# A change to a kernel

A Trainium2 kernel in raw Bass. Each change is traced through the code before it is run; then its result is given, and at the end why.

## The inputs

From the reference program:

~~~python
D_MODEL = 1024
BATCH = 1
SEQ = 512
DEPTH = 2
N_A_LAYERS = DEPTH // 2
N_B_LAYERS = DEPTH - N_A_LAYERS
D_FF = 4 * D_MODEL
NORM_EPS = 1e-6
CHUNK = 128
SGU_WIDTH = D_MODEL
SGU_GROUPS = 8
SGU_GROUP_DIM = SGU_WIDTH // SGU_GROUPS
N_HEADS = 16
N_KV_HEADS = 4
HEADS_PER_GROUP = N_HEADS // N_KV_HEADS
HEAD_DIM = D_MODEL // N_HEADS
CMP_BLOCK = 32
CMP_STRIDE = 16
CMP_HIDDEN = 4 * HEAD_DIM
SEL_BLOCK = 64
N_SELECT = 16
WINDOW = 512
Q_BLOCK = 16
N_BRANCH = 3
FORCE_SCORE = 1e4
DEPTH_2 = 1
D_MIX = D_MODEL
SB_HEADS = 8
SB_HEAD_DIM = 64
SB_WIDTH = SB_HEADS * SB_HEAD_DIM
DF_HEADS = 4
DF_HEAD_DIM = 64
DF_V_DIM = 2 * DF_HEAD_DIM
DF_QK_WIDTH = DF_HEADS * 2 * DF_HEAD_DIM
DF_WIDTH = DF_HEADS * DF_V_DIM
IN_COLS = 4 * SB_WIDTH + 2 * DF_QK_WIDTH + 2 * DF_WIDTH
BLOCK_Q = 128
EPS = 1e-6
_drawn_inputs = setup_inputs
def setup_inputs(seed=0):
    out = dict(first_inputs(seed))
    for name, value in second_inputs(seed + 1).items():
        if name != "x":
            out[name + "_2"] = value
    return out
def setup_inputs(seed=0):
    import zlib
    import numpy as np
    out = dict(_drawn_inputs(seed))
    spreads = {}
    factors = {'a_ln_b': 3.959,
     'cmp_b1': 6.476,
     'cmp_b2': 3.415,
     'norm_g_2': 8.0,
     'b_ada_2': 8.0,
     'q_norm_g_2': 8.0,
     'k_norm_g_2': 8.0,
     'lambda_q1_2': 4.761,
     'lambda_k1_2': 8.0,
     'lambda_q2_2': 64.0,
     'lambda_k2_2': 64.0,
     'subln_g_2': 36.606}
    for name, (base, spread) in spreads.items():
        noise = np.random.default_rng([zlib.crc32(name.encode()), seed]).standard_normal(out[name].shape)
        drawn = base * np.exp(spread * noise) if base else spread * noise
        out[name] = __import__('jax').numpy.asarray(drawn.astype(out[name].dtype))
    for name, factor in factors.items():
        out[name] = (out[name] * factor).astype(out[name].dtype)
    return out
~~~

## The kernel

This version passes the check below. Parts that the changes do not touch are left out, as marked.

~~~python
import math
import numpy as np
import concourse.bass as bass
from concourse import mybir
F32 = mybir.dt.float32
F32R = mybir.dt.float32r
BF16 = mybir.dt.bfloat16
ALU = mybir.AluOpType
ACT = mybir.ActivationFunctionType
AX_X = mybir.AxisListType.X
RADD = bass.bass_isa.ReduceOp.add
P = 128
T, D = 512, 1024
TT = T // P
# ... lines 15 to 20 left out
HEADS, GROUPS, HD = 16, 4, 64
# ... lines 22 to 51 left out
    return sum(a for a, _ in FREED[:group]), sum(d for _, d in FREED[:group])
def program(nc, x, c, ada_w, ada_b, norm_g, a_w_in, a_ln_g, a_ln_b, a_w_s, a_b_s, a_w_out, kv_ada_w,
# ... lines 54 to 57 left out
    def at(name, shape, dt, offset):
        return nc.alloc_sbuf_tensor_at(name, shape, dt, offset=offset)
# ... lines 60 to 63 left out
    X, _ = sb("X", [P, TT, D])
    Y, o_y = sb("Y", [P, TT, D])
    HTh, o_ht = sb("HTh", [P, KT, T], F32R)
    HTl, o_htl = sb("HTl", [P, KT, T], F32R)
    HIDh, o_hid = sb("HIDh", [P, KT, T], F32R)
    HIDl, o_hidl = sb("HIDl", [P, KT, T], F32R)
    RAW, o_raw = sb("RAW", [P, 4, 2048])
    WL = at("WL", [P, 4, 2048], F32R, o_raw)
    WH, o_w = sb("WH", [P, 4, 2048], F32R)
    MRAW, o_mraw = sb("MRAW", [P, 2, 4, 512])
    MACC, o_macc = sb("MACC", [P, 512])
    MROW, _ = sb("MROW", [P, 512])
    GB, _ = sb("GB", [P, 2, 512])
    GATE, o_gate = sb("GATE", [P, 3, D])
    RB, o_rb = sb("RB", [P, 2, 512])
    SQ, _ = sb("SQ", [P, 2, 512])
    IDENT, _ = sb("IDENT", [P, P])
    C1, _ = sb("C1", [P, PAR1])
    C02, _ = sb("C02", [P, P + PAR2])
    MCOL, _ = sb("MCOL", [P, P])
    AB, _ = sb("AB", [P, 2, 8])
    AB2, _ = sb("AB2", [P, 2, 8])
    SCT, _ = sb("SCT", [P, 2, 8])
    CS, _ = sb("CS", [P, 8])
    ST, _ = sb("ST", [P, 3, 8])
    EPST, _ = sb("EPST", [P, 1])
    GT, o_gt = sb("GT", [P, TT, GROUPS * 4 * 3])
    SM, _ = sb("SM", [P, 48])
    NS, _ = sb("NS", [P, 2, TT])
    ONES, _ = sb("ONES", [P, 1])
    assert top[0] <= nc.sbuf_usable_end, (top[0], nc.sbuf_usable_end)
    PR1 = at("PR1", [PAR1, P], F32, o_gate)
    PR0 = at("PR0", [P, P], F32, o_gate + 512)
    PR2 = at("PR2", [PAR2, P], F32, o_gate + 1024)
    XR = at("XR", [P, 4, T], F32, o_y)
    M3 = [at("M3a", [P, 4, 512], F32, o_w + 24576), at("M3b", [P, 4, 512], F32, o_y + 8192)]
    UT = at("UT", [P, KT, T], F32, o_y)
# ... lines 101 to 106 left out
    BS = at("BS", [P, 8, P], F32, o_gate + 2 * 4096)
    RQ = at("RQ", [P, 4, 256], F32, o_rb)
    E2 = at("E2", [P, 2, KT, 256], F32, o_y)
    QT = at("QT", [P, KT, T], F32, o_y)
    GROW = at("GROW", [48, T], F32, o_rb + 4096)
    KDh = at("KDh", [P, 2, GROUPS, T], F32R, o_ht)
    KDl = at("KDl", [P, 2, GROUPS, T], F32R, o_ht + 16384)
    VT = at("VT", [P, 2, TT, GROUPS * HD], F32, o_macc)
    R = at("R", [P, 2, GROUPS, T // 2], F32, o_rb)
    CW1 = [at("CW1k", [P, 16, 256], F32, o_mraw), at("CW1v", [P, 16, 256], F32, o_hid)]
    RP = at("RP", [P, 2, 2, 8, GROUPS, CMP], F32, o_hid + 16384)
    w_at = [o_w]
    def scratch(name, shape, dt=F32):
        t = at(name, shape, dt, w_at[0])
        w_at[0] += -(-int(np.prod(shape[1:])) * 4 // 32) * 32
        assert w_at[0] <= o_w + 32768
        return t
    QS = scratch("QS", [P, 4, T], F32R)
    PB = at("PB", [P, 4, 512], F32, o_rb)
# ... lines 126 to 130 left out
    HC = scratch("HC", [P, 2, GROUPS * CMP])
    W2K, W2V = scratch("W2K", [P, 2, 2, HD]), scratch("W2V", [P, 2, HD])
    B2V = scratch("B2V", [CMP, HD])
    assert w_at[0] <= o_w + 24576
    w_at[0] = o_w + 24576
    OM, OA = scratch("OM", [P, 2, 6 * HD]), scratch("OA", [P, 2, P])
    second = [at(n, [P, 4, T], F32, o) for n, o in (
        ("SQT", o_hid), ("SKT", o_hid + 8192), ("SV", o_hid + 16384), ("SG", o_hid + 24576),
# ... lines 139 to 150 stand in the diff
    MB = at("MB", [P, 512], F32R, o_gate + 4096)
    SID = at("SID", [P, 2, P], F32R, o_gate + 6144)
    MBF = at("MBF", [P, 512], F32, o_gate + 7168)
    FQ = at("FQ", [P, 2, T], F32, o_macc + 4096)
    DB = at("DB", [P, 4, 512], F32, o_ht)
    DT = at("DT", [P, 2, 512], F32, o_htl)
    DO = at("DO", [P, 4, 512], F32, o_hid + 16384)
    DF = at("DF", [P, 2, 512], F32, o_hid + 24576)
    PS = nc.alloc_psum_tensor("PS", [P, 8, 512], F32)
    def sem(name):
        return nc.alloc_semaphore(name)
    par1_in, par_in, ws_in, ln_in, bs_in = (sem(n) for n in ("par1_in", "par_in", "ws_in", "ln_in", "bs_in"))
    x_in = [sem(f"x_in{tt}") for tt in range(TT)]
    pool_c, ones_c = sem("pool_consts"), sem("ones")
    w_in = [sem(f"w_in{s}") for s in range(4)]
    w_hi, w_lo, w_used = sem("w_hi"), sem("w_lo"), sem("w_used")
    m_in = [sem("m_in0"), sem("m_in1")]
    m3_in, w_first = [sem("m3_in0"), sem("m3_in1")], sem("w_first")
    m_acc, m_red, m_c, m_post, gb_in = (sem(n) for n in ("m_acc", "m_red", "m_c", "m_post", "gb_in"))
    full, ev_a, ev_d = sem("full"), sem("ev_a"), sem("ev_d")
    tile_hi, tile_rdy = sem("tile_hi"), sem("tile_rdy")
    cols, act_c, coef = sem("cols"), sem("act_c"), sem("coef")
    n_sq, n_sd, n_rs, n_y, n_x, n_xn, n_full = (sem(n) for n in (
        "n_sq", "n_sd", "n_rs", "n_y", "n_x", "n_xn", "n_full"))
    coef0, x_raw, x_ev = sem("first_coefs"), sem("x_raw"), sem("x_scaled")
    mix_t, mix_w, mix_b, mix_e, mix_cr = (sem("mix_" + n) for n in (
        "turned", "weights", "bias", "bias_moved", "bias_ready"))
    relu_rdy, relu_sq = sem("relu_rdy"), sem("relu_sq")
    n_s1, n_bi, n_g1, n_ev, n_e2, t2_hi, t2_rdy = (sem(n) for n in (
        "n_first_sum", "n_first_bias", "n_first_gated", "n_turned", "n_turned2", "tile2_hi", "tile2_rdy"))
    ln_st, ln_sd, ln_v, mix_c = sem("ln_st"), sem("ln_sd"), sem("ln_v"), sem("mix_c")
    cw0_in = sem("cw0_in")
    cw_in, rp_c, hc_f, hc_r, kc_f, kc_r = (sem(n) for n in (
        "cw_in", "rp_c", "hc_full", "hc_rdy", "kc_full", "kc_rdy"))
    k_hi, k_lo, kc_full32 = sem("k_hi"), sem("k_lo"), sem("kc_full32")
    a_sh, a_st, a_sc, a_mx, a_nm, a_ex, a_rc, a_t, a_pta, a_ptd, a_pv = (sem("nsa_" + n) for n in (
        "staged_hi", "staged", "scores", "max", "negmax", "exp", "coef", "turned", "pt_act", "pt_dve", "pv"))
# ... lines 188 to 195 stand in the diff
        "slope", "staged_a", "staged_b", "scores", "negmax", "exp", "recip", "diff", "turned", "pt", "pv", "out"))
    d_sq, d_ss, d_sd, d_rs, d_on, d_ot, d_f = (sem("d_o_" + n) for n in (
        "sq", "ss", "sd", "rs", "on", "turned", "gated"))
    pool_passed, sync_passed = sem("pool_passed"), sem("sync_passed")
    out_rdy, out_done = sem("out_rdy"), sem("out_done")
    def cols_of(w, at_, n=512):
        return w.rearrange("(k p) n -> p k n", p=P)[:, :, bass.ds(at_, n)]
    ada = [ada_w[layer] for layer in range(2)]
# ... lines 204 to 216 left out
    SB_HEADS = 8
    def sync_program(sp):
        n = Count()
        def half_weight(w, col, u):
            src = w.rearrange("(k p) n -> p k n", p=P)[:, bass.ds(4 * (u % 2), 4), bass.ds(col, 512)]
            sp.dma_start(RAW[:, u, :].rearrange("p (k n) -> p k n", k=4), src).then_inc(w_in[u], 16)
        def weight(w, col, cols_=512, rows=0, between=None):
            for h in range(2):
                u = 2 * n.chunk + h
                if u >= 4 and h == 0:
                    sp.wait_ge(w_used, n.chunk - 1)
                elif u >= 4:
                    sp.wait_ge(full, 4 * CHUNK_GROUP[n.chunk - 2] + 4)
                src = w.rearrange("(k p) n -> p k n", p=P)[:, bass.ds(rows + 4 * h, 4), bass.ds(col, cols_)]
                dst = RAW[:, u % 4, 0:4 * cols_].rearrange("p (k n) -> p k n", k=4)
                sp.dma_start(dst, src).then_inc(w_in[u % 4], 16)
# ... lines 233 to 235 left out
        def mod(which, chunk, gate=None, meanwhile=(None, None)):
            m = n.mod
            w, b = mod_src[which]
            src = cols_of(w, chunk * 512)
            for h in range(2):
                if m == 4:
                    sp.wait_ge(m_acc, 20 + 4 * h)
                elif m >= 1:
                    sp.wait_ge(m_acc, 8 * m + 4 * h - 4)
                sp.dma_start(MRAW[:, h], src[:, 4 * h:4 * h + 4, :]).then_inc(m_in[h], 16)
                if meanwhile[h] is not None:
                    load_x(meanwhile[h])
            if gate is not None:
                g_row, g_col = gate
                if m >= 1:
                    sp.wait_ge(m_post, m)
                sp.dma_start(GB[:, 0, :], b[None, bass.ds(chunk * 512, 512)].to_broadcast([P, 512])
                             ).then_inc(gb_in, 32 if g_row is None else 16)
                if g_row is not None:
                    sp.dma_start(GB[:, 1, :], g_row[None, bass.ds(g_col, 512)].to_broadcast([P, 512])
# ... lines 256 to 258 left out
        def rows(dst, at_, src):
            k = src.shape[0]
            sp.dma_start(dst[at_:at_ + k, :], src).then_inc(par1_in if dst is PR1 else par_in, 16)
        def load_x(tt):
            sp.dma_start(X[:, tt, :], x[0, tt * P:(tt + 1) * P, :]).then_inc(x_in[tt], 16)
# ... lines 264 to 276 left out
        for half in range(2):
            s = slice(HD * half, HD * half + HD)
            sp.dma_start(PR2[Q_B2:Q_B2 + 1, s], cmp_b2[0:1, :]).then_inc(par_in, 16)
            sp.dma_start(PR2[Q_QG:Q_QG + 1, s], q_norm_g_2).then_inc(par_in, 16)
            sp.dma_start(PR2[Q_KG:Q_KG + 1, s], k_norm_g_2).then_inc(par_in, 16)
# ... lines 282 to 286 left out
        sp.dma_start(WSR[:], a_w_s[0].rearrange("g t s -> t g s")).then_inc(ws_in, 16)
        sp.dma_start(LNB[:], a_ln_b.to_broadcast([P, D])).then_inc(ln_in, 16)
        half_weight(a_w_in[0], D + 512, 2)
        mod(0, 3)
        for h in range(2):
            sp.dma_start(M3[h][:], cols_of(ada[0], 512)[:, 4 * h:4 * h + 4, :]).then_inc(m3_in[h], 16)
# ... lines 293 to 336 left out
        sp.wait_ge(m_acc, 8 * n.mod)
        sp.dma_start(CW1[0][:], cmp_w1[0].rearrange("(m p) n -> p m n", p=P)).then_inc(cw0_in, 16)
        weight(b_w_out[0], 0)
        g = group_of["compress"]
        sp.wait_ge(full, 4 * g)
        sp.dma_start(CW1[1][:], cmp_w1[1].rearrange("(m p) n -> p m n", p=P)).then_inc(cw_in, 16)
        for half in range(2):
            sp.dma_start(W2K[:, :, half, :], cmp_w2[0].rearrange("(k p) d -> p k d", p=P)).then_inc(cw_in, 16)
        sp.dma_start(W2V[:], cmp_w2[1].rearrange("(k p) d -> p k d", p=P)).then_inc(cw_in, 16)
        sp.dma_start(B2V[:], cmp_b2[1:2, :].to_broadcast([CMP, HD])).then_inc(cw_in, 16)
        weight(b_w_out[0], 512)
        ff_weight(1, 0, [])
        sp.wait_ge(a_om, GROUPS * BLOCKS)
# ... lines 350 to 353 left out
        sp.wait_ge(m_red, n.mod)
        for i, v in enumerate((lambda_q1_2, lambda_q2_2, lambda_k1_2, lambda_k2_2)):
            sp.dma_start(LAM[:, i, :], v.to_broadcast([P, HD])).then_inc(lam_in, 16)
# ... lines 357 to 360 left out
        for i in range(2):
            for tt in range(TT):
                c_ = slice(512 * i, 512 * i + 512)
                sp.wait_ge(out_rdy, TT * i + tt + 1)
                sp.dma_start(out[0, tt * P:(tt + 1) * P, c_], X[:, tt, c_]).then_inc(out_done, 16)
        sp.wait_ge(out_done, 16 * 2 * TT)
    def pool_program(pool):
# ... lines 368 to 375 left out
        pool.memset(IDENT[:], 0.0).then_inc(pool_c, 1)
        pool.memset(EPST[:], EPS).then_inc(pool_c, 1)
        pool.memset(ONES[:], 1.0).then_inc(ones_c, 1)
        pool.wait_ge(pool_c, 2)
        pool.affine_select(out=IDENT[:], in_=IDENT[:], compare_op=ALU.not_equal, fill=1.0, base=0,
                           pattern=[[-1, P]], channel_multiplier=1).then_inc(pool_c, 1)
        pool.wait_ge(ws_in, 16)
        pool.affine_select(out=WSR[:], in_=WSR[:], compare_op=ALU.is_ge, fill=0.0, base=0,
                           pattern=[[0, 8], [-1, P]], channel_multiplier=1).then_inc(pool_c, 1)
# ... lines 385 to 388 left out
        pool.tensor_tensor(flat(MIXC[:]), flat(MIXC[:]), flat(BS[:]), ALU.add).then_inc(mix_cr, 1)
        for _ in range(6):
            mod()
        for _ in range(18):
            mod()
        pool.wait_ge(full, 4 * group_of["compress"])
        pool.memset(MD[:], 0.0).then_inc(pool_c, 1)
        pool.memset(MCM[:], 0.0).then_inc(pool_c, 1)
        pool.memset(IDB[:], 0.0).then_inc(pool_c, 1)
        pool.memset(KCF[:], 0.0).then_inc(pool_c, 1)
        pool.wait_ge(pool_c, 8)
        pool.affine_select(out=MD[:], in_=MD[:], compare_op=ALU.is_ge, fill=NEG, base=0,
                           pattern=[[-1, P]], channel_multiplier=1).then_inc(pool_c, 1)
        pool.affine_select(out=MCM[:], in_=MCM[:], compare_op=ALU.is_ge, fill=NEG, base=-(CMP_BLOCK - 1),
                           pattern=[[P, TT], [-CMP_STRIDE, CMP]], channel_multiplier=1).then_inc(pool_c, 1)
        pool.affine_select(out=IDB[:], in_=IDB[:], compare_op=ALU.not_equal, fill=1.0, base=0,
                           pattern=[[-1, P]], channel_multiplier=1).then_inc(pool_c, 1)
        def stage_hi(j, tile, done):
            for e in range(2):
                s = slice(HD * e, HD * e + HD)
                if e:
                    pool.wait_ge(a_sh, done + 1)
                    pool.sem_inc(pool_passed, 1)
                pool.tensor_copy(QS[s, 2 * j + e:2 * j + e + 1, :], QT[s, bass.ds(tile, 1), :]).then_inc(a_sh, 1)
        def stage_lo(j, tile, done):
            for e in range(2):
                s, o = slice(HD * e, HD * e + HD), slice(HD * (1 - e), HD * (1 - e) + HD)
                q = slice(2 * j + e, 2 * j + e + 1)
                pool.wait_ge(*((a_st, done + 1) if e else (a_sh, done + 2)))
                pool.sem_inc(pool_passed, 1)
                pool.tensor_tensor(QS[o, q, :], QT[s, bass.ds(tile, 1), :], QS[s, q, :].bitcast(F32),
                                   ALU.subtract).then_inc(a_st, 1)
        pool.wait_ge(ev_a, freed(33)[0])
        pool.wait_ge(pool_c, 11)
# ... lines 423 to 425 left out
        with pool.Fori(0, GROUPS) as g:
            for b in range(BLOCKS):
# ... lines 428 to 430 left out
                pool.tensor_tensor(oa, om[:, 0:P], om[:, P:2 * P], ALU.add).then_inc(a_o1, 1)
                pool.wait_ge(a_o1, g * BLOCKS + (b + 1))
                pool.sem_inc(pool_passed, 1)
                pool.tensor_tensor(oa, oa, om[:, 2 * P:3 * P], ALU.add).then_inc(a_oa, 1)
# ... lines 435 to 442 left out
                    pool.wait_ge(a_st, g * 4 + 4)
                elif b == 4:
                    stage_hi(0, (2 * g + 2) % KT, g * 4 + 4)
                    pool.wait_ge(a_sh, g * 4 + 6)
                elif b == 5:
                    stage_lo(0, (2 * g + 2) % KT, g * 4 + 4)
                    pool.wait_ge(a_st, g * 4 + 6)
# ... lines 450 to 461 stand in the diff
        pool.affine_select(out=IDS[:], in_=IDS[:], compare_op=ALU.not_equal, fill=1.0, base=0,
                           pattern=[[-1, P]], channel_multiplier=1).then_inc(pool_c, 1)
        pool.iota(MBF[:], pattern=[[1, 512]], base=-384, channel_multiplier=-1,
                  allow_small_or_imprecise_dtypes=True).then_inc(pool_c, 1)
        for h in range(DF_HEADS):
            pool.memset(SLP[:, h:h + 1], 2.0 ** (-8.0 * (h + 1) / DF_HEADS)).then_inc(pool_c, 1)
        pool.wait_ge(pool_c, 23)
        pool.affine_select(out=MBF[:], in_=MBF[:], compare_op=ALU.is_ge, fill=NEG, base=384,
                           pattern=[[-1, 512]], channel_multiplier=1).then_inc(pool_c, 1)
# ... lines 471 to 479 stand in the diff
        pool.wait_ge(ev_a, freed(61)[0])
        for h in range(SB_HEADS):
            e, j = h % 2, h // 2
            s = slice(HD * e, HD * e + HD)
            if h >= 2:
                pool.wait_ge(z_z, 2 * h - 2)
            pool.tensor_copy(ZK[s, e, :], SKT[s, j, :]).then_inc(z_sk, 1)
        def stage_df(half, head, done):
            staged = (d_sa, d_sb)[half]
            for e in range(2):
                s, c_ = slice(HD * e, HD * e + HD), slice(256 * half, 256 * half + 256)
                pool.tensor_copy(FQ[s, e:e + 1, c_], DQ[s, bass.ds(head, 1), c_]).then_inc(staged, 1)
                pool.wait_ge(staged, done * 3 + (1 + e))
                pool.sem_inc(pool_passed, 1)
            pool.tensor_copy(SLP[:, 4 + half:5 + half], SLP[:, bass.ds(head, 1)]).then_inc(d_sl, 1)
            pool.wait_ge(d_sl, done * 2 + (1 + half))
            pool.sem_inc(pool_passed, 1)
# ... lines 497 to 502 stand in the diff
        pool.wait_ge(dn_n, 4)
        with pool.Fori(0, DF_HEADS) as h:
            for half in range(2):
                pool.wait_ge(d_sc, h * 8 + (4 + 4 * half))
                pool.sem_inc(pool_passed, 1)
                stage_df(half, (h + 1) % DF_HEADS, h + 1)
    BLOCKS = 8
# ... lines 510 to 534 left out
    SB_BANK, SB_COL, SB_AT = (0, 1, 0, 2), (0, 0, P, 0), (0, 512, P, 768)
    SB_PART = ((0, 768, 0), (768, 1280, 1024))
    def jobs(post):
        return [("P", 0), ("P", 1), ("N", 0), ("P", 2), ("N", 1), ("P", 3), ("N", 2), ("N", 3)] if post \
            else [("N", tt) for tt in range(TT)]
    def act_program(act):
# ... lines 541 to 544 left out
        def hi(u):
            act.wait_ge(w_in[u % 4], 16 * (u // 4 + 1))
            act.activation(WH[:, wslot(u), 0:width(u)], RAW[:, u % 4, 0:width(u)], ACT.Copy).then_inc(w_hi, 1)
        def split_next():
            hi(2 * n.chunk + 2)
            hi(2 * n.chunk + 3)
# ... lines 551 to 560 left out
        def squares(src, total, done):
            act.activation(junk[:, 0:src.shape[1]], src, ACT.Square, accum_out=total).then_inc(done, 1)
# ... lines 563 to 565 left out
        def scaled(k, src, done):
            if k >= 2:
                act.wait_ge(tile_rdy, k - 1)
            act.activation(RB[:, k % 2, :], src, ACT.Identity, scale=AB[:, 0, k:k + 1],
                           bias=AB[:, 1, k:k + 1]).then_inc(done, 1)
        def head():
# ... lines 572 to 578 left out
            hi(0)
# ... lines 580 to 583 left out
            hi(2)
            for k in range(4):
                act.wait_ge(full, 8 + k + 1)
                act.activation(XR[:, k, :], PS[:, k, :], ACT.Copy).then_inc(x_raw, 1)
# ... lines 588 to 604 left out
        def norm(from_psum, second=False):
# ... lines 606 to 619 left out
            def part(tt):
# ... lines 621 to 679 left out
        def to(dst, func=ACT.Copy, scale=1.0):
# ... lines 681 to 696 left out
        for k in range(KT):
            act.wait_ge(mix_c, 2 * k + 2)
            act.activation(HIDh[:, k, :], UT[:, k, :], ACT.Copy).then_inc(tile_hi, 1)
# ... lines 700 to 732 left out
        def queries(b, ps):
            if b == 0:
                act.wait_ge(t2_rdy, 16)
            act.activation(QT[:, b, :], ps, ACT.Copy, scale=0.125).then_inc(ev_a, 1)
        chunk(queries)
        chunk(to(lambda b: QT[:, 4 + b, :], scale=0.125))
        def gates(b, ps):
            if b == 0:
                act.activation(GROW[:], ps[0:48, :], ACT.Copy).then_inc(ev_a, 1)
# ... lines 742 to 751 left out
        def kv_br(br):
            def evict(b, ps):
                if b < 2:
                    for e in range(2):
                        for half in range(2):
                            last = act.activation(KDh[HD * half:HD * half + HD, br, 2 * b + e, :],
                                                  ps[HD * e:HD * e + HD, :], ACT.Copy)
                    last.then_inc(k_hi, 1)
                else:
                    t0 = 2 * (b - 2)
                    act.activation(VT[:, br, t0:t0 + 2, :].rearrange("p t d -> p (t d)"), ps, ACT.Copy
# ... lines 763 to 767 left out
        for j in range(2):
# ... lines 769 to 774 left out
            if j == 0:
                act.wait_ge(kc_f, 1)
                act.wait_ge(pool_c, 8)
# ... lines 778 to 795 left out
        def copy(g, u):
# ... lines 797 to 803 left out
            act.activation(PT[0:p, u % 4, 0:w], PS[0:p, 4 + u % 2, 0:w], ACT.Copy).then_inc(a_pta, 1)
        def out_hi(g, b):
            act.wait_ge(a_ot, g * BLOCKS + (b + 1))
            act.activation(HIDh[:, bass.ds(2 * g + b // TT, 1), P * (b % TT):P * (b % TT) + P],
                           PS[:, 6 + b % 2:7 + b % 2, 3 * P:4 * P], ACT.Copy).then_inc(a_oh, 1)
        def slot(t, g, before):
            each(exp, g, before, t, UNITS)
            each(copy, g, before, t - 2, UNITS)
            if t % 5 == 2:
                each(out_hi, g, before, (t - 12) // 5, BLOCKS)
            if g is None and t == 2:
                act.wait_ge(a_sc, GROUPS * UNITS)
                act.wait_ge(a_st, GROUPS * 4 + 2)
                hi(2 * n.chunk)
        over_groups(act, slot)
        act.wait_ge(a_pv, GROUPS * UNITS)
        hi(2 * n.chunk + 1)
# ... lines 821 to 825 left out
        def hi_two(u):
# ... lines 827 to 830 left out
            hi(u)
        hi_two(2 * SG_CHUNK)
        chunk(to(lambda b: SV[:, b, :]), split=False)
        hi_two(2 * SG_CHUNK + 1)
        def sb_exp(h, part):
            f, t, _ = SB_PART[part]
            act.wait_ge(z_az, 2 * h + part + 1)
            act.activation(AZ[h % 2][:, f:t], AZ[h % 2][:, f:t], ACT.Exp).then_inc(z_e, 1)
        def sb_log(h, part):
# ... lines 840 to 849 stand in the diff
        def df_unit(i):
            c_, b = i // 4, i % 4
            act.wait_ge(full, 4 * n.group + i + 1)
            if c_ < 2:
                act.activation(DSQ[i][:], PS[:, 7, :], ACT.Square).then_inc(dn_sq, 1)
                act.activation((DQ, DK)[c_][:, b, :], PS[:, 7, :], ACT.Copy).then_inc(ev_a, 1)
            elif c_ == 2:
                act.wait_ge(dn_n, b + 1)
                act.activation(DG[:, b, :], PS[:, 7, :], ACT.Silu).then_inc(ev_a, 1)
            else:
                if b < 3:
                    act.wait_ge(dn_n, 5 + b)
                act.activation(DV[:, b, :], PS[:, 7, :], ACT.Copy).then_inc(ev_a, 1)
        def norm_root(i):
            act.wait_ge(dn_ss, i + 1)
            act.activation(DSQ[i][:], PS[:, 7, :], ACT.Sqrt, bias=EPST[:]).then_inc(dn_sd, 1)
        for part in range(2):
            sb_exp(0, part)
        act.wait_ge(lam_c, 3)
# ... lines 869 to 874 stand in the diff
        gate_unit(3)
# ... lines 876 to 890 stand in the diff
            if h % 2:
                hi_two(2 * DF_CHUNK + h + 2)
        n.group, n.chunk = 67, OUT_CHUNK
        act.wait_ge(z_pv, SB_HEADS)
        def df_exp(u, back):
            L = P * (u % 8 // 2 + 1)
            act.wait_ge(d_nm, back(u + 1))
# ... lines 898 to 901 left out
        with act.Fori(0, DF_HEADS) as h:
            for i in range(4):
# ... lines 904 to 906 left out
                act.activation(DT[:, i % 2, 0:P * (i + 1)], PS[:, 4 + i % 2, 0:P * (i + 1)], ACT.Copy
# ... lines 908 to 916 left out
        for h in range(DF_HEADS):
            act.wait_ge(d_f, h + 1)
            act.activation(HTh[:, h + 4, :], DF[:, h % 2, :], ACT.Copy).then_inc(tile_hi, 1)
# ... lines 920 to 922 left out
    def evict_raw(copy, done, b, ps):
# ... lines 924 to 929 left out
        last.then_inc(done, 1)
    PSF = PS[:].rearrange("p b n -> p (b n)")
    def dve_program(dve):
        n = Count()
        jobs, xs, gated, norms, second_sets = [0], [0], [0], [0], [0]
        def width(u):
            return 4 * 48 if u // 2 == GATE_CHUNK else 2048
        def lo(u, at_=None):
            dve.wait_ge(w_hi, at_ or u + 1)
            dve.tensor_tensor(WL[:, u % 4, 0:width(u)], RAW[:, u % 4, 0:width(u)],
                              WH[:, wslot(u), 0:width(u)].bitcast(F32), ALU.subtract).then_inc(w_lo, 1)
        def lo_half(u, i):
            s = slice(1024 * i, 1024 * i + 1024)
            dve.wait_ge(w_hi, u + 1)
            last = dve.tensor_tensor(WL[:, u % 4, s], RAW[:, u % 4, s], WH[:, u % 4, s].bitcast(F32), ALU.subtract)
# ... lines 945 to 947 left out
        def split_next():
            lo(2 * n.chunk + 2)
            lo(2 * n.chunk + 3)
        def mod_acc(vec, acc=MACC[:], after=None, part=range(KT), raw=None):
# ... lines 952 to 956 left out
            for k in part:
# ... lines 958 to 961 left out
                src = MRAW[:, k // 4, k % 4, :] if raw is None else raw[k // 4][:, k % 4, :]
                if k == 0:
                    dve.tensor_scalar(acc, src, vec[:, 0:1], None, ALU.mult).then_inc(m_acc, 1)
                else:
                    dve.wait_ge(m_acc, 8 * m + k)
                    dve.scalar_tensor_tensor(out=acc, in0=src, scalar=vec[:, k:k + 1], in1=acc,
                                             op0=ALU.mult, op1=ALU.add).then_inc(m_acc, 1)
        def mod_post(dst, gate=False):
            m = n.mod
            dve.wait_ge(m_red, m + 1)
            if gate:
                dve.wait_ge(gb_in, 32 * (n.gate + 1))
                dve.tensor_tensor(GB[:, 0, :], GB[:, 0, :], MROW[:], ALU.add).then_inc(m_c, 1)
# ... lines 975 to 980 left out
            else:
# ... lines 982 to 985 left out
                dve.tensor_reduce(dst, t, AX_X, ALU.add).then_inc(m_post, 1)
# ... lines 987 to 1019 left out
        def head():
# ... lines 1021 to 1025 left out
            def column(i, ch):
                src = PS[:, 4 if i < 2 else 3, 256 + 4 * i:260 + 4 * i]
                dve.wait_ge(m_red, i + 1)
                dve.tensor_copy(MCOL[:, 4 * ch:4 * ch + 4], src).then_inc(m_post, 1)
# ... lines 1030 to 1071 left out
        def norm(row, sets, from_psum, mods=()):
# ... lines 1073 to 1077 left out
            else:
                for tt in range(TT):
                    y = Y[:, tt, 0:512]
                    dve.wait_ge(n_s1, gated[0] + tt + 1)
# ... lines 1082 to 1088 left out
            def add(tt):
                y = Y[:, tt, 512:1024]
                if not from_psum:
                    dve.wait_ge(full, 4 * tail + tt + 1)
                    dve.tensor_tensor(y, y, bank(tail, tt), ALU.add).then_inc(ev_d, 1)
# ... lines 1094 to 1236 left out
        def ff(layer, sets):
            def relu2(first_k):
                def evict(b, ps):
# ... lines 1240 to 1247 left out
                    dve.tensor_tensor(HIDl[:, k, :], SQ[:, k % 2, :], HIDh[:, k, :].bitcast(F32),
                                      ALU.subtract).then_inc(tile_rdy, 1)
                    dve.sem_inc(ev_d, 1)
                return evict
            def add_y(q, i):
                def evict(b, ps):
# ... lines 1254 to 1257 left out
                    else:
                        dve.tensor_tensor(y, y, ps, ALU.add).then_inc(ev_d, 1)
# ... lines 1260 to 1292 left out
        def kv_br(br):
            def evict(b, ps):
                i = 2 * br + b
                if b < 2:
                    dve.wait_ge(k_hi, i + 1)
                    for e in range(2):
                        s, h = slice(HD * e, HD * e + HD), 2 * b + e
                        dve.tensor_tensor(KDl[s, br, h, :], ps[s, :], KDh[s, br, h, :].bitcast(F32),
                                          ALU.subtract).then_inc(k_lo, 1)
# ... lines 1302 to 1312 left out
        for j in range(2):
            for half in range(2):
                for h in range(GROUPS):
                    pos = C02[:, P + Q_POS + 16 * j + 8 * half:P + Q_POS + 16 * j + 8 * half + 8]
                    dve.tensor_tensor(RP[:, j, half, :, h, :],
                                      R[:, j, h, :].rearrange("p (c m) -> p m c", m=8)[:, :, half:half + CMP],
                                      pos[:, :, None].to_broadcast([P, 8, CMP]), ALU.add).then_inc(rp_c, 1)
# ... lines 1320 to 1322 left out
        dve.tensor_tensor(KCl[:], KCF[:], KCh[:].bitcast(F32), ALU.subtract).then_inc(kc_r, 1)
        dve.wait_ge(kc_f, 2)
        dve.wait_ge(cw_in, 80)
        dve.tensor_tensor(VC[:], PS[0:CMP, 5, 0:GROUPS * HD].rearrange("p (g d) -> p g d", g=GROUPS),
                          B2V[:, None, :].to_broadcast([CMP, GROUPS, HD]), ALU.add).then_inc(kc_r, 1)
# ... lines 1328 to 1372 left out
        def out_lo(g, b):
            out_ = (slice(None), bass.ds(2 * g + b // TT, 1), slice(P * (b % TT), P * (b % TT) + P))
            dve.wait_ge(a_oh, g * BLOCKS + (b + 1))
            dve.tensor_tensor(HIDl[out_], PS[:, 6 + b % 2:7 + b % 2, 3 * P:4 * P],
                              HIDh[out_].bitcast(F32), ALU.subtract).then_inc(a_ol, 1)
        def slot(t, g, before):
# ... lines 1379 to 1385 left out
            if t % 5 == 4:
                each(out_lo, g, before, (t - 14) // 5, BLOCKS)
            if g is None and t == 5:
                lo(2 * n.chunk)
        over_groups(dve, slot)
        dve.wait_ge(a_ol, GROUPS * BLOCKS + 2)
        for _ in range(8):
            dve.sem_inc(tile_rdy, 1)
        n.tile += 8
        lo(2 * n.chunk + 1)
# ... lines 1396 to 1399 left out
        lo(2 * SG_CHUNK)
        lo(2 * SG_CHUNK + 1)
# ... lines 1402 to 1405 left out
        dve.tensor_reduce(SM[:, 32:34], LAM[:, 0:2, :], AX_X, ALU.add).then_inc(lam_c, 1)
        def minus_abs(h, part):
            f, t, c_ = SB_PART[part]
            e, at_ = h % 2, 2 * h + part + 1
            z = PSF[:, 1536 * e + c_:1536 * e + c_ + t - f]
            dve.wait_ge(z_z, at_)
            dve.tensor_scalar(SP_[e][:, f:t], z, 0.0, None, ALU.max).then_inc(z_rl, 1)
            dve.wait_ge(z_rl, at_)
            dve.scalar_tensor_tensor(out=AZ[e][:, f:t], in0=SP_[e][:, f:t], scalar=-2.0, in1=z,
                                     op0=ALU.mult, op1=ALU.add).then_inc(z_az, 1)
        def softplus(h, part):
# ... lines 1417 to 1423 stand in the diff
            dve.wait_ge(z_pv, h + 1)
            if h >= 2:
                dve.wait_ge(z_ol, h - 1)
            dve.tensor_tensor(RB[s, 0, :], PS[s, 6, :], SG[s, j, :], ALU.mult).then_inc(z_f, 1)
            dve.wait_ge(z_f, h + 1)
            dve.tensor_copy(SBH[s, j, :], RB[s, 0, :]).then_inc(z_oh, 1)
            dve.wait_ge(z_oh, h + 1)
            dve.tensor_tensor(SBL[s, j, :], RB[s, 0, :], SBH[s, j, :].bitcast(F32), ALU.subtract
                              ).then_inc(z_ol, 1)
        def normed_tile(i):
            t = (DQ, DK)[i // 4][:, i % 4, :]
            gain = (SM[:, 40:41], C02[:, P + Q_KG:P + Q_KG + 1])[i // 4]
            dve.wait_ge(dn_sd, i + 1)
            dve.reciprocal(DSQ[i][:], DSQ[i][:]).then_inc(dn_r, 1)
# ... lines 1438 to 1449 stand in the diff
                          ).then_inc(lam_c, 1)
        dve.wait_ge(lam_c, 6)
        dve.tensor_scalar(SM[:, 41:42], SM[:, 42:43], -LAM_INIT, None, ALU.add).then_inc(lam_c, 1)
        for i in range(2):
            lo(2 * DF_CHUNK + i)
        for h in range(SB_HEADS):
# ... lines 1456 to 1470 stand in the diff
        n.group, n.chunk = 67, OUT_CHUNK
        def negmax(u, at_):
            dve.wait_ge(d_sc, at_)
            dve.tensor_reduce(SM[:, u % 4:u % 4 + 1], PS[:, u % 4, 0:P * (u % 8 // 2 + 1)], AX_X, ALU.max,
                              negate=True).then_inc(d_nm, 1)
        dve.wait_ge(lam_c, 7)
        for _ in range(2):
# ... lines 1478 to 1480 left out
        lo(2 * n.chunk + 1)
        with dve.Fori(0, DF_HEADS) as h:
            for i in range(5):
                if i < 4:
# ... lines 1485 to 1494 left out
                    dve.scalar_tensor_tensor(out=DB[:, a, 0:L], in0=DB[:, a + 1, 0:L],
                                             scalar=SM[:, 30 + i % 2:31 + i % 2], in1=DB[:, a, 0:L], op0=ALU.mult,
                                             op1=ALU.add).then_inc(d_nr, 1)
# ... lines 1498 to 1505 left out
        for h in range(DF_HEADS):
            dve.wait_ge(d_sq, h + 1)
            dve.tensor_reduce(SM[:, 8 + 4 * h:12 + 4 * h], DB[:, h, :].rearrange("p (q d) -> p q d", q=TT), AX_X,
                              ALU.add).then_inc(d_ss, 1)
# ... lines 1510 to 1516 left out
        for h in range(DF_HEADS):
# ... lines 1518 to 1524 left out
            dve.tensor_tensor(HTl[:, h + 4, :], DF[:, h % 2, :], HTh[:, h + 4, :].bitcast(F32), ALU.subtract
                              ).then_inc(tile_rdy, 1)
        n.tile += 8
        def add_out(i):
            def evict(b, ps):
# ... lines 1530 to 1533 left out
                dve.tensor_tensor(r, r, y, ALU.add).then_inc(out_rdy, 1)
# ... lines 1535 to 1539 left out
    def pe_program(pe):
# ... lines 1541 to 1558 left out
        def three(po, k, s, kind, th, tl, u, c_=slice(0, 512)):
# ... lines 1560 to 1566 left out
            for i, (a, b_) in enumerate(ops):
                mm = pe.matmul(po, a, b_, start=(k == 0 and i == 0), stop=(k == KT - 1 and i == 2),
                               skip_group_check=True)
            return mm
        def chunk(kind, th, tl, width=512, mixed=False, early=None, between=None):
# ... lines 1572 to 1576 left out
            for k, b in order:
# ... lines 1578 to 1604 left out
                for i, (po, a, b_) in enumerate(ops):
                    mm = pe.matmul(po, a, b_, start=(k == 0 and i == 0), stop=(k == KT - 1 and i == len(ops) - 1),
                                   skip_group_check=len(ops) > 3)
# ... lines 1608 to 1767 left out
        for c_ in range(2):
# ... lines 1769 to 1838 left out
        pe.wait_ge(pool_c, 11)
        pe.wait_ge(ev_a, freed(37)[0])
        pe.wait_ge(ev_d, freed(37)[1])
        for _ in range(2):
# ... lines 1843 to 1845 left out
        def scores(g, u):
# ... lines 1847 to 1853 left out
            for e in (range(2) if u % 5 == 0 else (e,)):
# ... lines 1855 to 1863 left out
                pe.matmul(out_, q, kh, start=True, stop=False, skip_group_check=True)
                pe.matmul(out_, q, kl, start=False, stop=False, skip_group_check=True)
                mm = pe.matmul(where, IDB[:], mask, start=False, stop=True, skip_group_check=True)
            mm.then_inc(a_sc, 1)
        def turn(g, u):
            b, j, qt, br, e, L = unit(u)
            pe.wait_ge(a_ex, g * UNITS + (u + 1))
            if begun(g, u, 2):
                done, at_u, whole = copied(u - 2)
                pe.wait_ge(done, g * whole + at_u)
# ... lines 1874 to 1883 left out
        def values(g, u):
            b, j, qt, br, e, L = unit(u)
            done, at_u, whole = copied(u)
            pe.wait_ge(done, g * whole + at_u)
# ... lines 1888 to 1891 left out
            if u % 5 == 0:
                for e in range(2):
                    mm = pe.matmul(PS[:, o:o + 1, HD * e:HD * e + HD], PT[0:CMP, u % 4, P * e:P * e + P],
                                   VC[:, bass.ds(g, 1), :], start=True, stop=True, skip_group_check=True)
            else:
                c_ = HD * (2 * br + e)
                for kt in range(qt + 1):
                    mm = pe.matmul(PS[:, o, c_:c_ + HD], PT[:, u % 4, P * kt:P * kt + P],
                                   VT[:, br - 1, kt, bass.ds(g * HD, HD)], start=(kt == 0), stop=(kt == qt),
                                   skip_group_check=True)
# ... lines 1902 to 1931 left out
        def make_z(h):
            e, j = h % 2, h // 2
            pe.wait_ge(z_sk, h + 1)
            for k in (0, 2, 1, 3):
                st, b, c_ = 3 - k, 3 * e + SB_BANK[k], SB_COL[k]
                pe.matmul(PS[:, b, c_:c_ + T - P * st], ZK[:, e, P * st:P * st + P],
                          SQT[:, j, P * st:T], start=(k != 2), stop=False, skip_group_check=True)
# ... lines 1939 to 1967 stand in the diff
        make_z(1)
        for b in range(4):
            pe.wait_ge(ev_a, freed(62)[0] + b - 1 if b >= 2 else freed(62)[0])
            product("A", b, 7 - b % 2)
# ... lines 1972 to 1983 stand in the diff
                pe.wait_ge(ev_a, units)
            sb_values(h)
            pe.wait_ge(dn_sq, h + 1)
            pe.wait_ge(ev_a, units + 2 * h + 1)
            pe.matmul(PS[:, 7, :], BONE[:], DSQ[h][:], start=True, stop=True).then_inc(dn_ss, 1)
            if h < SB_HEADS - 2:
                make_z(h + 2)
            pe.wait_ge(dn_sd, h + 1)
            product(kind, 2 * (h % 2) + 1, 7)
        def scores(u, head, at_, ex=None):
# ... lines 1994 to 1998 left out
            if at_ is not None:
                pe.wait_ge((d_sa, d_sb)[i // 2], at_)
                pe.sem_inc(pe_passed, 1)
            pe.matmul(out_, FQ[:, u % 2, P * i:P * i + P], DK[:, bass.ds(head, 1), 0:L], start=True, stop=False,
                      skip_group_check=True)
            pe.matmul(PS[:, u % 4, 0:L], SID[:, i // 2, :], MB[:, 384 - P * i:512], start=False, stop=True,
                      skip_group_check=True).then_inc(d_sc, 1)
# ... lines 2006 to 2011 left out
        pe.wait_ge(z_f, SB_HEADS)
        with pe.Fori(0, DF_HEADS) as h:
            def df_values(i):
# ... lines 2015 to 2017 left out
                for kt in range(i + 1):
                    mm = pe.matmul(PS[:, 6 + i % 2:7 + i % 2, 0:P], DT[:, i % 2, P * kt:P * kt + P],
                                   DV[:, kt:kt + 1, bass.ds(h * P, P)], start=(kt == 0), stop=(kt == i),
                                   skip_group_check=True)
# ... lines 2022 to 2050 left out
    with nc.Block() as block:
        @block.sync
        def _(sp):
            sync_program(sp)
        @block.gpsimd
        def _(pool):
            pool_program(pool)
        @block.scalar
        def _(act):
            act_program(act)
        @block.vector
        def _(dve):
            dve_program(dve)
        @block.tensor
        def _(pe):
# ... lines 2066 to 2084 left out
~~~

## The check

Each version is built for the chip and then run in the instruction-level simulator with its race detector on. The run must end, and the outputs must be finite and agree with the reference within bounds. A version can fail by a data race, a semaphore race, a deadlock, NaN or inf, wrong values, a read of memory that it has not written, or a refusal by the build. The simulator fills memory that was never written with NaN and refuses most reads of bytes that still belong to an earlier tile. The race detector takes semaphore waits and drains, with what follows from them, as order. Queue order serves between TensorE's matmuls and transposes, except in the row-tile case below; on another engine it does not order a compute instruction's write after an earlier compute instruction's read, whatever the distance. It also counts as data races, when nothing orders them, two engines on one PSUM bank and 32-partition quadrant, reads included; two matmuls from different row tiles of one tiling mode into one bank and quadrant; and two Pool instructions in which different Q7 cores both read or both write the same 16 partitions, the cores being counted from each operand's start partition. A wait on an engine's compute instruction covers its earlier compute instructions. Most reads of SBUF or PSUM bytes last written under another tensor's name are refused, padding included.

## Change 1, to the kernel above

~~~diff
--- before.py
+++ after.py
@@ -139,12 +139,16 @@
         ("DQ", o_y), ("DK", o_y + 8192), ("DG", o_mraw), ("DV", o_mraw + 8192))]
     SQT, SKT, SV, SG, DQ, DK, DG, DV = second
     SBH, SBL = at("SBH", [P, 4, T], F32R, o_hid), at("SBL", [P, 4, T], F32R, o_hid + 8192)
-    DSQ = [at(f"DSQ{i}", [P, T], F32, o_mraw + 2048 * i if i < 7 else o_macc + 2048) for i in range(8)]
+    DSQ = [at(f"DSQ{i}", [P, T], F32, o_mraw + 2048 * i if i < 7 else o_macc) for i in range(8)]
     LAM = at("LAM", [P, 4, HD], F32, o_macc)
-    SLP = at("SLP", [P, 8], F32, o_macc + 1024)
+    SLP = at("SLP", [P, 8], F32, o_gt)
     SP_ = [at(f"SP{e}", [P, 1280], F32, o_w + 16384 + 5120 * e) for e in range(2)]
     AZ = [at("AZ0", [P, 1280], F32, o_w + 26624), at("AZ1", [P, 1280], F32, o_gate + 7168)]
-    TRI, NON = (at(n, [P, P], F32, o_rb + 2048 + 512 * i) for i, n in enumerate(("TRI", "NON")))
+    SPH = [at(f"SPH{e}", [P, 1280], F32R, o_w + 16384 + 5120 * e) for e in range(2)]
+    SPL = [at("SPL0", [P, 1280], F32R, o_w + 26624), at("SPL1", [P, 1280], F32R, o_gate + 7168)]
+    LOWER, LOWER_L = (at(n, [P, 768], dt, o_macc + 2048) for n, dt in (("LOWER", F32), ("LOWER_L", F32R)))
+    LOWER_H = at("LOWER_H", [P, 640], F32R, o_macc + 5120)
+    TRI, NON = (at(n, [P, P], F32R, o_rb + 2048 + 512 * i) for i, n in enumerate(("TRI", "NON")))
     MS, IDS = (at(n, [P, P], BF16, o_rb + 3072 + 256 * i) for i, n in enumerate(("MS", "IDS")))
     BONE = at("BONE", [P, P], F32, o_rb + 3584)
     ZK = SQ
@@ -188,8 +192,10 @@
     a_om, a_o1, a_oa, a_ot, a_oh, a_ol = (sem("nsa_" + n) for n in (
         "gated", "half_sum", "sum", "sum_turned", "out_hi", "out_lo"))
     pe_passed = sem("pe_passed")
-    z_sk, z_z, z_rl, z_az, z_e, z_l, z_sp, z_r, z_a, z_pv, z_f, z_oh, z_ol = (sem("sb_" + n) for n in (
-        "keys_staged", "z", "relu", "abs", "e", "log", "softplus", "rem", "a", "pv", "gated", "out_hi", "out_lo"))
+    z_sk, z_z, z_rl, z_az, z_e, z_l, z_sp, z_sh, z_sl, z_c, z_ch, z_cl = (sem("sb_" + n) for n in (
+        "keys_staged", "z", "relu", "abs", "e", "log", "softplus", "softplus_hi", "softplus_lo", "lower", "lower_hi",
+        "lower_lo"))
+    z_r, z_a, z_pv, z_f, z_oh, z_ol = (sem("sb_" + n) for n in ("rem", "a", "pv", "gated", "out_hi", "out_lo"))
     lam_in, lam_c, dn_sq, dn_ss, dn_sd, dn_r, dn_n = (sem("df_" + n) for n in (
         "lam_in", "lam", "sq", "ss", "sd", "r", "n"))
     d_sl, d_sa, d_sb, d_sc, d_nm, d_ex, d_rc, d_nr, d_t, d_pt, d_pv, d_o = (sem("d_" + n) for n in (
@@ -450,12 +456,12 @@
         for _ in range(6):
             mod()
         pool.wait_ge(full, 4 * 60)
-        pool.memset(TRI[:], -1.0).then_inc(pool_c, 1)
-        pool.memset(NON[:], -1.0).then_inc(pool_c, 1)
+        pool.memset(TRI[:].bitcast(F32), -1.0).then_inc(pool_c, 1)
+        pool.memset(NON[:].bitcast(F32), -1.0).then_inc(pool_c, 1)
         pool.memset(MS[:], 0.0).then_inc(pool_c, 1)
         pool.memset(IDS[:], 0.0).then_inc(pool_c, 1)
         pool.wait_ge(pool_c, 15)
-        pool.affine_select(out=TRI[:], in_=TRI[:], compare_op=ALU.is_ge, fill=0.0, base=0,
+        pool.affine_select(out=TRI[:], in_=TRI[:].bitcast(F32), compare_op=ALU.is_ge, fill=0.0, base=0,
                            pattern=[[-1, P]], channel_multiplier=1).then_inc(pool_c, 1)
         pool.affine_select(out=MS[:], in_=MS[:], compare_op=ALU.is_ge, fill=NEG, base=-1,
                            pattern=[[1, P]], channel_multiplier=-1).then_inc(pool_c, 1)
@@ -471,9 +477,8 @@
         pool.wait_ge(pool_c, 24)
         pool.tensor_copy(MB[:], MBF[:]).then_inc(pool_c, 1)
         pool.memset(ZK[:], 0.0).then_inc(pool_c, 1)
-        pool.memset(FQ[:], 0.0).then_inc(pool_c, 1)
         pool.memset(BONE[:], 0.0).then_inc(pool_c, 1)
-        pool.wait_ge(pool_c, 28)
+        pool.wait_ge(pool_c, 27)
         for e in range(2):
             s = slice(HD * e, HD * e + HD)
             pool.memset(BONE[s, s], 1.0 / HD).then_inc(pool_c, 1)
@@ -497,6 +502,9 @@
             pool.tensor_scalar(SID[:, half, :], IDENT[:], SLP[:, 4 + half:5 + half], None, ALU.mult
                                ).then_inc(staged, 1)
             pool.wait_ge(staged, done * 3 + 3)
+        pool.wait_ge(z_r, 3 * SB_HEADS)
+        pool.memset(FQ[:], 0.0).then_inc(pool_c, 1)
+        pool.wait_ge(pool_c, 30)
         pool.wait_ge(dn_n, 1)
         stage_df(0, 0, 0)
         stage_df(1, 0, 0)
@@ -840,10 +848,17 @@
             f, t, _ = SB_PART[part]
             act.wait_ge(z_e, 2 * h + part + 1)
             act.activation(AZ[h % 2][:, f:t], AZ[h % 2][:, f:t], ACT.Ln, bias=1.0).then_inc(z_l, 1)
-        def sb_weights(h, b):
-            f, t = ((0, 512), (512, 768), (768, 1280))[b]
-            act.wait_ge(z_r, 3 * h + b + 1)
+        def sb_weights(h, i):
+            b, f, t = ((1, 512, 768), (0, 0, 512), (2, 768, 1280))[i]
+            act.wait_ge(z_r, 3 * h + i + 1)
             act.activation(AZ[h % 2][:, f:t], PS[:, 3 * (h % 2) + b, 0:t - f], ACT.Exp).then_inc(z_a, 1)
+        def softplus_hi(h, part):
+            f, t, _ = SB_PART[part]
+            act.wait_ge(z_sp, 2 * h + part + 1)
+            act.activation(SPH[h % 2][:, f:t], AZ[h % 2][:, f:t], ACT.Copy).then_inc(z_sh, 1)
+        def lower_hi(h):
+            act.wait_ge(z_c, 3 * h + 3)
+            act.activation(LOWER_H[:], LOWER[:, 0:640], ACT.Copy).then_inc(z_ch, 1)
         def gate_unit(b):
             act.wait_ge(full, 4 * n.group + b + 1)
             act.activation(SG[:, b, :], PS[:, 7 - b % 2, :], ACT.Silu).then_inc(ev_a, 1)
@@ -869,6 +884,9 @@
         act.activation(SM[:, 34:36], SM[:, 32:34], ACT.Exp).then_inc(lam_c, 1)
         for part in range(2):
             sb_log(0, part)
+        for part in range(2):
+            softplus_hi(0, part)
+        lower_hi(0)
         for b in range(3):
             gate_unit(b)
         hi_two(2 * DF_CHUNK)
@@ -876,15 +894,20 @@
         hi_two(2 * DF_CHUNK + 1)
         n.group += 1
         for h in range(SB_HEADS):
-            for b in range(3):
-                sb_weights(h, b)
+            for i in range(3):
+                sb_weights(h, i)
             if h < SB_HEADS - 1:
                 for part in range(2):
                     sb_exp(h + 1, part)
                 for part in range(2):
                     sb_log(h + 1, part)
             df_unit(2 * h)
+            if h < SB_HEADS - 1:
+                for part in range(2):
+                    softplus_hi(h + 1, part)
             norm_root(h)
+            if h < SB_HEADS - 1:
+                lower_hi(h + 1)
             if h % 2:
                 hi_two(2 * DF_CHUNK + h + 1)
             df_unit(2 * h + 1)
@@ -1417,7 +1440,28 @@
             f, t, _ = SB_PART[part]
             e = h % 2
             dve.wait_ge(z_l, 2 * h + part + 1)
-            dve.tensor_tensor(SP_[e][:, f:t], SP_[e][:, f:t], AZ[e][:, f:t], ALU.add).then_inc(z_sp, 1)
+            dve.tensor_tensor(AZ[e][:, f:t], SP_[e][:, f:t], AZ[e][:, f:t], ALU.add).then_inc(z_sp, 1)
+        def lower_sums(h):
+            sp = AZ[h % 2]
+            dve.wait_ge(z_sp, 2 * h + 1)
+            if h >= 1:
+                dve.wait_ge(z_r, 3 * h)
+            dve.tensor_copy(LOWER[:].rearrange("p (a b) -> p a b", a=2)[:, :, 0:P], sp[:, P:7 * P].rearrange("p (a b) -> p a b", a=2)[:, :, 0:P]
+                            ).then_inc(z_c, 1)
+            dve.tensor_tensor(LOWER[:, 512:640], sp[:, 640:768], sp[:, 0:P], ALU.add).then_inc(z_c, 1)
+            dve.wait_ge(z_c, 3 * h + 2)
+            dve.tensor_tensor(LOWER[:, P:384], sp[:, 256:512], LOWER[:, 384:640], ALU.add).then_inc(z_c, 1)
+        def softplus_lo(h, part):
+            f, t, _ = SB_PART[part]
+            e = h % 2
+            dve.wait_ge(z_sh, 2 * h + part + 1)
+            if part == 0:
+                dve.wait_ge(z_c, 3 * h + 3)
+            dve.tensor_tensor(SPL[e][:, f:t], AZ[e][:, f:t], SPH[e][:, f:t].bitcast(F32), ALU.subtract
+                              ).then_inc(z_sl, 1)
+        def lower_lo(h):
+            dve.wait_ge(z_ch, h + 1)
+            dve.tensor_tensor(LOWER_L[:, 0:640], LOWER[:, 0:640], LOWER_H[:].bitcast(F32), ALU.subtract).then_inc(z_cl, 1)
         def sb_gate(h):
             e, j = h % 2, h // 2
             s = slice(HD * e, HD * e + HD)
@@ -1438,12 +1482,16 @@
             dve.wait_ge(dn_r, i + 1)
             dve.scalar_tensor_tensor(out=t, in0=t, scalar=gain, in1=DSQ[i][:], op0=ALU.mult, op1=ALU.mult
                                      ).then_inc(dn_n, 1)
-        dve.wait_ge(pool_c, 30)
+        dve.wait_ge(pool_c, 29)
         for h in range(2):
             for part in range(2):
                 minus_abs(h, part)
         for part in range(2):
             softplus(0, part)
+        lower_sums(0)
+        for part in range(2):
+            softplus_lo(0, part)
+        lower_lo(0)
         dve.wait_ge(lam_c, 4)
         dve.tensor_tensor(SM[:, 42:43], SM[:, 35:36], SM[:, 34:35], ALU.subtract).then_inc(lam_c, 1)
         dve.tensor_scalar(SM[:, 43:44], C02[:, P + Q_SUB:P + Q_SUB + 1], 1.0 - LAM_INIT, None, ALU.mult
@@ -1456,15 +1504,20 @@
             if h < SB_HEADS - 1:
                 for part in range(2):
                     softplus(h + 1, part)
+                lower_sums(h + 1)
+                for part in range(2):
+                    softplus_lo(h + 1, part)
             sb_gate(h)
+            if h < SB_HEADS - 1:
+                lower_lo(h + 1)
             if h < SB_HEADS - 2:
                 for part in range(2):
                     minus_abs(h + 2, part)
-            normed_tile(h)
             if h % 2:
                 for i in range(1, 3):
                     if h + i < SB_HEADS + 1:
                         lo(2 * DF_CHUNK + h + i)
+            normed_tile(h)
         dve.wait_ge(z_ol, SB_HEADS)
         for _ in range(4):
             dve.sem_inc(tile_rdy, 1)
@@ -1939,29 +1992,42 @@
                 mm = pe.matmul(PS[:, b, c_:c_ + P], IDS[:], MS[:], start=False, stop=False, skip_group_check=True)
                 if k in (1, 3):
                     mm.then_inc(z_z, 1)
-        def minus_sums(h, k, done=False):
+        def minus_sums(h):
             e = h % 2
-            st, b, c_ = 3 - k, 3 * e + SB_BANK[k], SB_COL[k]
-            for i in range(k + 1):
-                N = P * (i + 1)
-                mm = pe.matmul(PS[:, b, c_ + P * (k - i):c_ + T - P * st], TRI[:] if i == k else NON[:],
-                               SP_[e][:, SB_AT[i]:SB_AT[i] + N], start=False, stop=(i == k),
-                               skip_group_check=True)
-            if done:
-                mm.then_inc(z_r, 1)
+            hi, lo = SPH[e], SPL[e]
+            def add(m, b, c_, n_, src, at_):
+                return pe.matmul(PS[:, 3 * e + b, c_:c_ + n_], m[:], src[:, at_:at_ + n_], start=False, stop=True,
+                                 skip_group_check=True)
+            pe.wait_ge(z_sl, 2 * h + 1)
+            for src in (hi, lo):
+                add(NON, 1, P, P, src, 0)
+                mm = add(TRI, 1, 0, 256, src, 512)
+            mm.then_inc(z_r, 1)
+            for src in (hi, lo):
+                add(TRI, 0, 0, 512, src, 0)
+            pe.wait_ge(z_cl, h + 1)
+            for src in (LOWER_H, LOWER_L):
+                mm = add(NON, 0, 256, 256, src, 384)
+            mm.then_inc(z_r, 1)
+            pe.wait_ge(z_sl, 2 * h + 2)
+            for src in (hi, lo):
+                add(TRI, 2, 0, 512, src, 768)
+            for src in (LOWER_H, LOWER_L):
+                mm = add(NON, 2, P, 384, src, 0)
+            mm.then_inc(z_r, 1)
         def sb_values(h):
             e = h % 2
             if h >= 2:
                 pe.wait_ge(z_f, h - 1)
-            for b, ks in enumerate(((0, 2), (1,), (3,))):
-                pe.wait_ge(z_a, 3 * h + b + 1)
+            for i, ks in ((2, (0, 2, 1)), (3, (3,))):
+                pe.wait_ge(z_a, 3 * h + i)
                 for k in ks:
                     st = 3 - k
                     mm = pe.matmul(PS[HD * e:HD * e + HD, 6, P * st:T], SV[:, st, HD * h:HD * h + HD],
                                    AZ[e][:, SB_AT[k]:SB_AT[k] + P * (k + 1)], start=(k == 0), stop=(k == 3),
                                    skip_group_check=True)
             mm.then_inc(z_pv, 1)
-        pe.wait_ge(pool_c, 30)
+        pe.wait_ge(pool_c, 29)
         pe.wait_ge(ev_a, freed(61)[0])
         make_z(0)
         pe.wait_ge(ev_a, freed(61)[0] + 2)
@@ -1972,12 +2038,7 @@
         units = freed(63)[0]
         for h in range(SB_HEADS):
             kind = "AAAB"[h // 2]
-            pe.wait_ge(z_sp, 2 * h + 1)
-            minus_sums(h, 0)
-            minus_sums(h, 2, True)
-            minus_sums(h, 1, True)
-            pe.wait_ge(z_sp, 2 * h + 2)
-            minus_sums(h, 3, True)
+            minus_sums(h)
             pe.wait_ge(ev_a, units + 2 * h - (h == 0))
             product(kind, 2 * (h % 2), 7)
             if h == 0:
~~~

### Trace

1. The hunks, in order.
- Layout: `DSQ[7]` moves to `o_macc`, `SLP` to `o_gt`. `SPH` aliases `SP_`, `SPL` aliases `AZ`. `LOWER`/`LOWER_L` sit at `o_macc+2048`, `LOWER_H` at `o_macc+5120`. `TRI`, `NON` become F32R.
- Semaphores: `z_sh, z_sl, z_c, z_ch, z_cl` added.
- Pool: `TRI`, `NON` memsets through `bitcast(F32)`; the `FQ` memset moves behind `z_r`; `pool_c` 28 becomes 27.
- ACT: `sb_weights` reads banks 1, 0, 2; `softplus_hi`, `lower_hi` added and called.
- DVE: `softplus` writes `AZ`; `lower_sums`, `softplus_lo`, `lower_lo` added; `pool_c` 29; `normed_tile` moves behind `lo`.
- PE: `minus_sums` rewritten, `sb_values` waits regrouped, `pool_c` 29.

2. Bytes. `MACC` is 0–2048 from `o_macc`, `MROW` 2048–4096, `GB` 4096–8192. `LOWER` takes 2048–5120, `LOWER_H` 5120–7680, `FQ` 4096–8192. No new space is allocated.
- Does `FQ` collide with `LOWER_L`/`LOWER_H`? The memset follows `pool.wait_ge(z_r, 24)`, the increment of the last matmul of `minus_sums(7)`, which follows `z_cl` 8 and so `z_ch` 8. `pool_c` 30 then precedes `stage_df`. Closed.
- `DSQ[7]` covers `LAM` (0–1024) and the old `SLP`, which has moved. ACT writes it in `df_unit(7)`, after `act.wait_ge(lam_c, 3)`. The increments before the printed reduce are left out.
- The first `LOWER` write lands on `MROW`/`GB`. DVE has passed `z_rl` waits on its own instructions, covering its earlier reads, and `pool_c` 29 covers Pool's.
- `SLP` is written after `full` 240. The last readers of `GT` are left out.

3. `pool_c`. 11, four memsets give 15, three selects 18, iota 19, four memsets 23, select 24, `MB` copy 25, `ZK` 26, `BONE` 27. The wait on 27 matches; two `BONE` blocks give 29, the value DVE and PE wait for; `FQ` gives 30. The last `ZK` copy (partitions 64–127) is ordered before the `FQ` memset through `z_sk` 8, `make_z(7)` and `z_r` 24, so no two Q7 cores meet unordered.

4. Values. `SB_AT` places block k=0 at 0:128, k=2 at 128:512, k=1 at 512:768, k=3 at 768:1280. Write s for the softplus.
- The copy splits 768 columns into two runs of 384: `LOWER[0:128]` = s[128:256], `LOWER[384:512]` = s[512:640].
- `LOWER[512:640]` = s[640:768] + s[0:128]; `LOWER[128:384]` = s[256:512] + `LOWER[384:640]`.
- Bank 1: old code added `NON`·s[0:128] at 128:256 and `TRI`·s[512:768] at 0:256; the new adds are the same.
- Bank 0: `TRI` over 0:512 serves k=0 and k=2. Old `NON` terms were s[512:768] at 256:512 and s[0:128] at 384:512, which is `LOWER[384:640]` at 256:512.
- Bank 2: old terms s[128:512] at 128:512, s[512:768] at 256:512, s[0:128] at 384:512, which is `LOWER[0:384]` at 128:512.
All adds have `start=False` on columns that `make_z` wrote, so they accumulate. Hi plus lo restores s. `sb_values` keeps the order 0, 2, 1, 3. The sums agree.

5. Names and order within a head.
- `softplus` reads `SP_` and `AZ` (written by Ln, `z_l`). `softplus_hi` overwrites `SP_` as `SPH` only after `z_sp`.
- `softplus_lo` turns `AZ` into `SPL` after `z_sh`; for part 0 also after `z_c` 3h+3, the last `lower_sums` read of `AZ[0:768]`. Part 1 columns are not read by `lower_sums`.
- `z_c`: 1, 2, wait 2, 3 for h=0; 22, 23, wait 23, 24 for h=7. One engine increments it.
- `lower_hi` reads `LOWER[0:640]`, all written under that name, after `z_c` 3h+3. `lower_lo` rewrites it as `LOWER_L` after `z_ch`. PE reads columns 0:640 only, after `z_cl`.
- Does `sb_weights` overwrite `SPL` too early? i=0 writes 512:768 after `z_r` 3h+1, whose group is the only reader of those columns. i=1 writes 0:512 after 3h+2, i=2 writes 768:1280 after 3h+3. The Trainium skill, "TensorE: Matmul & The Clock Gate", states that matmuls finish in program order, so each last increment covers its group.

6. Across heads. `lower_sums(h)` waits `z_r` 3h (3 for h=1, 21 for h=7), after PE's reads of `LOWER_L`/`LOWER_H` and after `lower_lo(h-1)`. `lower_hi(h)` inherits this through `z_c`. `minus_abs(h+2)` overwrites `SPH[e]` and `AZ[e]` after `z_z`, raised by `make_z(h+2)`, which follows `minus_sums(h)` and `sb_values(h)` on PE. No gap remains here.

7. PSUM banks. ACT reads bank 3e+1 after `z_r` 3h+1 while PE writes 3e, then 3e after 3h+2 while PE writes 3e+2. DVE's reads of banks 3e, 3e+1 precede `z_sl` 2h+1, and of 3e+2 precede `z_sl` 2h+2. `make_z(h+2)` follows `z_a` 3h+3. Two engines never share a bank.

8. Cycles.
- Prologue: `softplus_hi(0)` needs `z_sp` 2, `lower_hi(0)` needs `z_c` 3, DVE needs `z_sh` 2 and `z_ch` 1; each producer comes first on its queue.
- `softplus_lo(h+1)` needs ACT past `df_unit(2h)`. That unit waits `dn_n` 1 at h=4, 3 at h=5, 5 at h=6, all from earlier DVE trips.
- `lower_lo(h+1)` needs `norm_root(h)`, hence `dn_ss` h+1, hence `sb_values(h)`, which needs only `z_a` and `z_f` h−1.
- `lo` before `normed_tile(h)`: h=5 needs `hi_two` after `df_unit(11)`, `dn_n` 4, done. h=7 needs only the one after `df_unit(14)`, `dn_n` 7 from `normed_tile(6)`. `df_unit(13)` waits `dn_n` 6, given in DVE's trip 5.
- The waits inside `hi_two` and `product` are left out.
The printed waits form no cycle.

9. Operand legality. `SPH`, `LOWER_H` are written as F32R by ACT, `SPL`, `LOWER_L` by DVE, all in SBUF. Every new matmul has F32R on both sides, 128 to 512 columns within one bank. `NON` is written only as F32 by the memset, and `TRI` gets an F32R output from `affine_select`; −1.0 and 0.0 are exact. Does the build accept these producers? The Trainium skill does not say, so this stays open. The printed semaphores total 140, against the 256 on the core, of which some are reserved.

10. Weighing. No race, cycle, stale read or wrong sum follows from the printed lines. The riskiest new access is `sb_weights` writing `AZ` over `SPL`, closed by `act.wait_ge(z_r, 3 * h + i + 1)` with the bank order 1, 0, 2; next is `FQ` over `LOWER_H`, closed by `pool.wait_ge(z_r, 3 * SB_HEADS)`. The one open point is a refusal of the F32R constants at build, possible but not shown. The forecast is a pass.

Verdict before the run: it passes the check (chance of passing: 66 in 100).

### Result

The version passed the check. It also gave the right result on a Trainium2 chip.

## Why change 1 passed

A near version read memory that it had not written, or went out of bounds:

~~~text
RuntimeError: Attempt to read data for sbuf tensor LOWER_148 (id: 105) accessed memory that's potentially conflicting with
  - LOWER2_150 (line 59, 
~~~

From that version to this one:

~~~diff
--- before.py
+++ after.py
@@ -147,7 +147,6 @@
     SPH = [at(f"SPH{e}", [P, 1280], F32R, o_w + 16384 + 5120 * e) for e in range(2)]
     SPL = [at("SPL0", [P, 1280], F32R, o_w + 26624), at("SPL1", [P, 1280], F32R, o_gate + 7168)]
-    LOWER, LOWER_L = at("LOWER", [P, 640], F32, o_macc + 2048), at("LOWER_L", [P, 640], F32R, o_macc + 2048)
-    LOWER2 = at("LOWER2", [P, 2, 384], F32, o_macc + 2048)
-    LOWER_H = at("LOWER_H", [P, 640], F32R, o_macc + 4608)
+    LOWER, LOWER_L = (at(n, [P, 768], dt, o_macc + 2048) for n, dt in (("LOWER", F32), ("LOWER_L", F32R)))
+    LOWER_H = at("LOWER_H", [P, 640], F32R, o_macc + 5120)
     TRI, NON = (at(n, [P, P], F32R, o_rb + 2048 + 512 * i) for i, n in enumerate(("TRI", "NON")))
     MS, IDS = (at(n, [P, P], BF16, o_rb + 3072 + 256 * i) for i, n in enumerate(("MS", "IDS")))
@@ -860,5 +859,5 @@
         def lower_hi(h):
             act.wait_ge(z_c, 3 * h + 3)
-            act.activation(LOWER_H[:], LOWER[:], ACT.Copy).then_inc(z_ch, 1)
+            act.activation(LOWER_H[:], LOWER[:, 0:640], ACT.Copy).then_inc(z_ch, 1)
         def gate_unit(b):
             act.wait_ge(full, 4 * n.group + b + 1)
@@ -1448,5 +1447,5 @@
             if h >= 1:
                 dve.wait_ge(z_r, 3 * h)
-            dve.tensor_copy(LOWER2[:, :, 0:P], sp[:, P:7 * P].rearrange("p (a b) -> p a b", a=2)[:, :, 0:P]
+            dve.tensor_copy(LOWER[:].rearrange("p (a b) -> p a b", a=2)[:, :, 0:P], sp[:, P:7 * P].rearrange("p (a b) -> p a b", a=2)[:, :, 0:P]
                             ).then_inc(z_c, 1)
             dve.tensor_tensor(LOWER[:, 512:640], sp[:, 640:768], sp[:, 0:P], ALU.add).then_inc(z_c, 1)
@@ -1463,5 +1462,5 @@
         def lower_lo(h):
             dve.wait_ge(z_ch, h + 1)
-            dve.tensor_tensor(LOWER_L[:], LOWER[:], LOWER_H[:].bitcast(F32), ALU.subtract).then_inc(z_cl, 1)
+            dve.tensor_tensor(LOWER_L[:, 0:640], LOWER[:, 0:640], LOWER_H[:].bitcast(F32), ALU.subtract).then_inc(z_cl, 1)
         def sb_gate(h):
             e, j = h % 2, h // 2
~~~

The easiest break was the naming of `LOWER`. The deciding rule comes from the check's description and the message: most reads of bytes last written under another tensor's name are refused.

In the near version the copy wrote `LOWER2[:, :, 0:P]`, a second tensor at `o_macc + 2048`. Its two runs are columns 0:128 and 384:512 of `LOWER`. The message names that pair: a read of `LOWER_148` conflicting with `LOWER2_150`. It names no instruction. The likely one is the add with input `LOWER[:, 384:640]`, the first read of those bytes.

The passing version widens `LOWER` to 768 columns, so the copy writes through `LOWER[:].rearrange("p (a b) -> p a b", a=2)[:, :, 0:P]`, the same columns under the reader's name. The two adds fill 512:640 and 128:384, so all of 0:640 is written as `LOWER`. Columns 640:768 stay unwritten under that name, and the slices `LOWER[:, 0:640]` in `lower_hi` and `lower_lo` keep off them. `LOWER_H` moves from 4608 to 5120, past the wider tensor's end (2048 + 3072).

The addresses copied are identical in both versions, so the refusal concerns names; no chip run of the near version is shown. Reuse across heads is ordered by `dve.wait_ge(z_r, 3 * h)`.

The trace in hindsight. The forecast was right. Steps 4 and 5 decided it: the copy lands on `LOWER[0:128]` and `LOWER[384:512]`, and `lower_hi` reads 0:640, "all written under that name".

The count in step 9 holds, as the printed names recount to 140.

Step 10 ranked `sb_weights` and `FQ` riskiest; the near version failed on the `LOWER` names instead.

Steps 2 and 8 rested on left-out lines: the early `lam_c` increments, the readers of `GT`, the waits in `hi_two` and `product`. The pass settles them for the check. It also settles step 9's doubt: the build accepts F32R `TRI` and `NON`, and the chip run gave the right result.

To carry over. When a change lays several tensors over the same SBUF bytes, list for each read the columns it covers and the name under which each column was last written. A strided write is safe for the rule on names when it goes through a `rearrange` of the tensor that is later read, with reads ordered after it and sliced to the written columns, and no write to them under another name in between.
